# A change to a kernel

A Trainium2 kernel in raw Bass. Each change is traced through the code before it is run; then its result is given, and at the end why.

## The inputs

From the reference program:

~~~python
D_MODEL = 1024
BATCH = 1
SEQ = 256
DEPTH = 2
GRID_W = 64
CTX_LEN = 256
EPS = 1e-6
N_MOD = 6
HEAD_DIM = 64
N_Q_HEADS = 8
N_KV_HEADS = 2
Q_PER_KV = N_Q_HEADS // N_KV_HEADS
WINDOW = 128
ATTN_BLOCK = 128
BAND = 3 * ATTN_BLOCK
ROPE_BASE = 10000.0
FNET_GROUPS = 4
FNET_GROUP_DIM = 128
FNET_WIDTH = FNET_GROUPS * FNET_GROUP_DIM
HYENA_WIDTH = 512
HYENA_ORDER = 2
SHORT_CONV = 3
FILTER_EMB = 33
FILTER_BANDS = (FILTER_EMB - 1) // 2
FILTER_HIDDEN = 64
DECAY_TARGET = 1e-2
FAST_DECAY_PCT = 0.3
SLOW_DECAY_PCT = 1.5
ATTN_WIDTH = N_Q_HEADS * HEAD_DIM
KV_WIDTH = N_KV_HEADS * HEAD_DIM
N_BRANCHES = 3
Q_OFF = 0
K_OFF = Q_OFF + ATTN_WIDTH
V_OFF = K_OFF + KV_WIDTH
F_OFF = V_OFF + KV_WIDTH
H_OFF = F_OFF + FNET_WIDTH
G_OFF = H_OFF + (HYENA_ORDER + 1) * HYENA_WIDTH
IN_WIDTH = G_OFF + N_BRANCHES * D_MODEL
N_EXPERTS = 16
N_GROUPS = 4
EXPERTS_PER_GROUP = N_EXPERTS // N_GROUPS
TOP_K = 2
EXPERT_FF = 1024
EXPERT_BLOCK = 128
~~~

The reference program's inputs, by name, type and shape:

~~~text
x: float32 [1, 256, 1024]
c: float32 [1, 1024]
ctx: float32 [1, 256, 1024]
c_ctx: float32 [1024]
w_mod: float32 [2, 1024, 6144]
b_mod: float32 [2, 6144]
norm_mix: float32 [2, 1024]
norm_ffn: float32 [2, 1024]
w_in: float32 [2, 1024, 5888]
attn_sink: float32 [2, 8]
conv_w: float32 [2, 3, 1536]
conv_b: float32 [2, 1536]
filt_w1: float32 [2, 33, 64]
filt_b1: float32 [2, 64]
filt_freq: float32 [2, 64]
filt_w2: float32 [2, 64, 64]
filt_b2: float32 [2, 64]
filt_w3: float32 [2, 64, 2048]
hyena_bias: float32 [2, 2, 512]
w_branch_attn: float32 [2, 512, 1024]
w_branch_fnet: float32 [2, 512, 1024]
w_branch_hyena: float32 [2, 512, 1024]
w_out: float32 [2, 1024, 1024]
w_router: float32 [1024, 16]
b_router: float32 [16]
w_exp_gate: float32 [2, 16, 1024, 1024]
w_exp_up: float32 [2, 16, 1024, 1024]
w_exp_down: float32 [2, 16, 1024, 1024]
norm_final: float32 [1024]
~~~

## The kernel

This version passes the check below. Parts that the changes do not touch are left out, as marked.

~~~python
from contextlib import ExitStack
import concourse.bass as bass
from concourse import mybir
F32 = mybir.dt.float32
F32R = mybir.dt.float32r
I32 = mybir.dt.int32
ALU = mybir.AluOpType
ACT = mybir.ActivationFunctionType
AX = mybir.AxisListType
P = 128
D = 1024
KB = D // P
SEQ = 256
DEPTH = 2
HD = 64
# ... lines 16 to 19 left out
HY = 512
CH = 512
# ... lines 22 to 27 stand in the diff
ROWS_PER_PART = 64
OVER_BLOCKS = [3, 1]
# ... lines 30 to 38 left out
C_EXP = C_MASK + 2 * 512
C_END = C_EXP + 64
# ... lines 41 to 44 left out
    T = tokens_of(l)
    S = list(range(len(T) // 2))
# ... lines 47 to 91 left out
    for br in range(3):
# ... lines 93 to 110 left out
    return out
def filter_jobs(l, g):
# ... lines 113 to 129 stand in the diff
    taker = dict(jobs)
    DONE = {n: i + 1 for i, n in enumerate(order)}
    TAKEN, seen = {}, {"act": 0, "dve": 0}
    for n in order:
        seen[taker[n]] += 1
        TAKEN[n] = seen[taker[n]]
    def w_in(l, name, n, cols):
# ... lines 137 to 146 stand in the diff
        last = tokens_of(l)[-1]
        for c in ("v", "x1", "x2", "q", "kv", "f"):
            mix.append((("in", l, c), w_in(l, c, 0, 256 if c == "kv" else CH), ("in", l, c, 3 if c == "kv" else last)))
        for br, (g, wb) in enumerate((("ga", "w_branch_attn"), ("gf", "w_branch_fnet"), ("gh", "w_branch_hyena"))):
# ... lines 151 to 153 left out
        for n in range(2):
            mix.append((("o", l, n), A["w_out"][l, :, n * CH:(n + 1) * CH].rearrange("(k p) n -> p k n", p=P),
                        ("o", l, n, last)))
    slot_at, loads, base_loads, n_mix = {}, [0] * N_RAW, [], 0
# ... lines 158 to 171 stand in the diff
        def sb(name, shape, dt=F32):
            return ctx.enter_context(nc.sbuf_tensor(name, shape, dt))
        def sem(name):
            return ctx.enter_context(nc.semaphore(name))
        bank = [ctx.enter_context(nc.psum_tensor(f"bank{i}", [P, 512], F32)) for i in range(8)]
        ring_at = -(-nc.sbuf_base // 32) * 32
        ring = sb("ring", [P, 6 * SLOT])
# ... lines 179 to 181 left out
        hT = sb("hT", [P, KB, 512])
        work_at = -(-nc.sbuf_base // 32) * 32
        work = sb("work", [P, 8192])
        mixed_at = -(-nc.sbuf_base // 32) * 32
        mixed = sb("mixed", [P, 7168])
        const = sb("const", [P, C_END])
# ... lines 188 to 203 left out
        spectra = lent(6144, 5120).rearrange("p (o b n) -> p o b n", o=2, b=5)
# ... lines 205 to 207 left out
        out_tmp = lent(7680, 512)
# ... lines 209 to 224 stand in the diff
        hrow = work[:, 6144:8192].rearrange("p (i n) -> p i n", i=2)
        four = work[:, 0:1280]
        S_buf = work[:, 0:1024].rearrange("p (i n) -> p i n", i=2)
        P_buf = work[:, 1024:2048].rearrange("p (i n) -> p i n", i=2)
        PT = work[:, 2048:3072].rearrange("p (i k n) -> p i k n", i=2, k=4)
# ... lines 230 to 239 left out
        qT = mixed[:, 0:2048].rearrange("p (j n) -> p j n", j=4)
# ... lines 241 to 243 left out
        yaT = mixed[:, 3072:5120].rearrange("p (j n) -> p j n", j=4)
# ... lines 245 to 250 left out
        hT_flat = hT[:, :, :].rearrange("p k n -> p (k n)")
# ... lines 252 to 254 left out
        def parts(name, shape, at):
            return nc.alloc_sbuf_tensor_at(name, shape, F32R, offset=at)
        w_hi = parts("w_hi", [P, N_SPLIT, HALF], ring_at + 4 * M)
        w_lo = parts("w_lo", [P, N_SPLIT, HALF], ring_at + 4 * (M + N_SPLIT * HALF))
        hexpT_hi = parts("hexpT_hi", [P, 2, KB, P], hT_at)
# ... lines 260 to 265 stand in the diff
        m_lo = parts("m_lo", [P, 2 * SLOT], ring_at)
        hT_hi = parts("hT_hi", [P, KB, 512], hT_at)
        hT_lo = parts("hT_lo", [P, 4, KB, P], x_at)
        branch_hi = parts("branch_hi", [P, 4, 512], ring_at + 4 * (M + 4096))
        branch_lo = [parts(f"branch_lo{br}", [P, 4, 512], mixed_at + 4 * at) for br, at in enumerate((3072, 5120, 0))]
# ... lines 271 to 277 stand in the diff
        fcol = sb("fcol", [64, DEPTH, 3])
# ... lines 279 to 284 left out
        idx_tok = sb("idx_tok", [P, 2, 4], I32)
# ... lines 286 to 295 stand in the diff
        hp_dram = nc.dram_tensor("hp_dram", (DEPTH * 2, SEQ + 2, 3 * HY), F32, kind="Internal").ap()
        ys_dram = nc.dram_tensor("ys_dram", (P * NE, D), F32, kind="Internal").ap()
# ... lines 298 to 303 left out
        const_loaded = sem("const_loaded")
# ... lines 305 to 312 stand in the diff
        dve_step = sem("dve_step")
        act_step = sem("act_step")
        mod_stored = sem("mod_stored")
        zero_ready = sem("zero_ready")
        zero_stored = sem("zero_stored")
        ab_loaded = sem("ab_loaded")
        g_loaded = sem("g_loaded")
# ... lines 320 to 324 left out
        filt_loaded = sem("filt_loaded")
# ... lines 326 to 332 stand in the diff
        split_hi = sem("split_hi")
        split_lo = sem("split_lo")
        split_used = sem("split_used")
# ... lines 336 to 379 left out
        over = [{n: sem(f"over{l}_{n}") for n in ("w", "idx", "xs", "xt", "xe", "gu", "s", "h", "ht", "he", "d", "ys",
                                                  "st", "got", "pace")} for l in range(DEPTH)]
        ctx.enter_context(nc.allow_non_contiguous_dma(reason="small vectors laid along the partitions"))
# ... lines 383 to 389 stand in the diff
                return w[l, e, :, n * CH:(n + 1) * CH].rearrange("(k p) n -> p k n", p=P)
            return w[l, bass.ds(e, 1), :, n * CH:(n + 1) * CH].rearrange("o (k p) n -> p (o k) n", p=P)
# ... lines 392 to 398 left out
        def quarter(key, q):
            cols = 256 if key[0] == "in" and key[2] == "kv" else CH
            at = slot_at[key][0] * SLOT + q * 2 * cols
            return slice(at, at + 2 * cols), 2 * cols
# ... lines 403 to 419 left out
        def _(sp):
            owner = [None] * N_RAW
            def wait_place(i):
                if owner[i] is not None:
                    sp.wait_ge(owner[i][0], owner[i][1])
            def conv_loads(l, c):
                T = tokens_of(l)
                i = 3 * T_BEFORE[l] + c * len(T)
                for b in range(2):
                    sp.wait_ge(hp_stored[b], 16 * (i + len(T)) // 2)
# ... lines 430 to 436 stand in the diff
                    .then_inc(convw_loaded, 16)
                for tb in T:
                    if i >= 2:
                        sp.wait_ge(conv_done, i - 1)
                    for j in range(3):
                        r = (tb % 2) * P + j
# ... lines 443 to 448 stand in the diff
                while n < until:
                    key, src, last = mix[n]
# ... lines 451 to 456 left out
                    for half in range(2):
                        wait_place(2 * s + half)
                        part = slice(half * k2, (half + 1) * k2)
                        sp.dma_start(dst[:, part, :], src[:, part, :]).then_inc(slot_loaded[2 * s + half], 16)
# ... lines 461 to 468 stand in the diff
                def load(e, p):
# ... lines 470 to 509 left out
            sp.wait_ge(final_ready, 2)
            sp.dma_start(out[0, P:2 * P, :], final_rows[:, 1, :]).then_inc(out_stored, 16)
            sp.wait_ge(out_stored, 32)
        @block.gpsimd
        def _(pool):
# ... lines 515 to 534 stand in the diff
            for r in (0, SEQ + 1):
                pool.dma_start(hp_dram[:, r, :], zeros).then_inc(zero_stored, 16)
# ... lines 537 to 561 stand in the diff
                if l > 0:
                    pool.dma_start(B_bc, rows_of(l, 0)).then_inc(ab_loaded, 16)
# ... lines 564 to 582 stand in the diff
                    pool.wait_ge(rows_ready, ROWS_AT[l, 1] + k + 1)
# ... lines 584 to 655 left out
        def _(act):
            took = [0]
            def take(name):
# ... lines 659 to 672 stand in the diff
                    ready(k)
                    if k >= 2:
                        act.wait_ge(squared, SQUARES[ph] + k - 1)
                    nc.scalar.activation(hrow[:, k % 2, :], x[:, tb, :], ACT.Square,
                                         accum_out=stat[:, 0, k:k + 1]).then_inc(squared, 1)
            def root(ph, nt):
                act.wait_ge(var_ready, ph + 1)
                nc.scalar.activation(stat[:, 2, 0:nt], stat[:, 1, 0:nt], ACT.Sqrt).then_inc(root_ready, 1)
            def split_high(key):
                c = SPLIT_NO[key]
# ... lines 683 to 689 stand in the diff
                            act.wait_ge(mm_done, DONE[SPLIT[c - 1][1]])
                    cols, n = quarter(key, q)
                    nc.scalar.activation(m_hi[:, q, 0:n], ring[:, cols], ACT.Copy).then_inc(split_hi, 1)
# ... lines 693 to 699 stand in the diff
                for tb in tbs:
# ... lines 701 to 705 left out
            def filter_step(l, g):
                if g < 2:
                    act.wait_ge(sin_in, 2 * l + g + 1)
                    nc.scalar.activation(hid[0:64, 2 + g, :], hid[0:64, 0, :], ACT.Sin).then_inc(sin_out, 1)
                if g in (2, 4):
                    o = g // 4
                    if o:
                        act.wait_ge(mm_done, DONE[("fn", l, 0)])
                    for d in range(2):
# ... lines 715 to 734 stand in the diff
                if l:
                    squares(2 * l, range(4), lambda k: act.wait_ge(combined, T_BEFORE[l - 1] + k + 1))
                    root(2 * l, 4)
                for tb in range(4):
# ... lines 739 to 744 stand in the diff
                        next(ahead)
# ... lines 746 to 945 left out
        def _(dve):
            steps = [0]
            took = [0]
            def link(ins):
                steps[0] += 1
                ins.then_inc(dve_step, 1)
                dve.wait_ge(dve_step, steps[0])
            def take(name):
# ... lines 954 to 980 stand in the diff
                link(nc.vector.tensor_scalar(h1, h0, INV_2PI, MAGIC, ALU.mult, ALU.add))
# ... lines 982 to 987 left out
            def taps(l, o):
# ... lines 989 to 997 left out
                for tt in range(2):
                    link(TT(filt_pm[:, 0, tt, :], filt[:, 0, tt, :], filt[:, 1, tt, :], ALU.add))
                    ins = TT(filt_pm[:, 1, tt, :], filt[:, 0, tt, :], filt[:, 1, tt, :], ALU.subtract)
                    link(ins) if tt == 0 else ins.then_inc(pm_ready, 1)
                dve.wait_ge(pm_ready, 2 * l + o + 1)
            def tap_norm(l, o):
                b = take(("fn", l, o))
                nc.vector.reciprocal(rnorm, b[:, :]).then_inc(dve_took, 1)
# ... lines 1006 to 1012 stand in the diff
                    dve.wait_ge(dve_took, took[0])
            def filter_step(l, g):
                if g < 2:
                    hidden_layer(l, g)
                elif g == 2:
                    taps(l, 0)
                elif g in (3, 5):
                    tap_norm(l, g // 4)
                elif g == 4:
                    tap_spectra(l, 0)
                    taps(l, 1)
                else:
                    tap_spectra(l, 1)
            def inverse_rms(ph, tbs):
                nt = len(tbs)
                dve.wait_ge(squared, [4, 8, 12, 14, 16][ph])
                nc.vector.tensor_scalar(stat[:, 1, 0:nt], stat[:, 0, 0:nt], 1.0 / D, EPS, ALU.mult, ALU.add)\
                    .then_inc(var_ready, 1)
                dve.wait_ge(root_ready, ph + 1)
                link(nc.vector.reciprocal(stat[:, 3, 0:nt], stat[:, 2, 0:nt]))
                link(TT(stat[:, 4, 0:nt], stat[:, 3, 0:nt], stat[:, 3, 0:nt], ALU.mult))
                link(TT(stat[:, 4, 0:nt], stat[:, 4, 0:nt], stat[:, 1, 0:nt], ALU.mult))
                link(nc.vector.tensor_scalar(stat[:, 4, 0:nt], stat[:, 4, 0:nt], -0.5, 1.5, ALU.mult, ALU.add))
                link(TT(stat[:, 3, 0:nt], stat[:, 3, 0:nt], stat[:, 4, 0:nt], ALU.mult))
            def split_low(key):
                for q in range(4):
                    dve.wait_ge(split_hi, 4 * SPLIT_NO[key] + q + 1)
# ... lines 1040 to 1058 stand in the diff
                TT(lo[:, tb, 4 * half:4 * half + 4, :], b[:, :].rearrange("p (k n) -> p k n", k=4),
                   hT_hi[:, 4 * half:4 * half + 4, tb * P:(tb + 1) * P].bitcast(F32), ALU.subtract).then_inc(dve_took, 1)
            def low_rows(l, tb):
                if l and tb < 2:
                    dve.wait_ge(x_stored, 16 * (tb + 1))
                for half in range(2):
# ... lines 1065 to 1072 stand in the diff
                        dve.wait_ge(mm_done, DONE[("hT", l, p, tbs[k - 2], 1)])
                        if p == 1:
# ... lines 1075 to 1105 left out
            for l in range(DEPTH):
# ... lines 1107 to 1199 left out
                for o in range(2):
# ... lines 1201 to 1218 left out
                    for s in range(nt // 2):
                        for tt in range(2):
# ... lines 1221 to 1224 left out
                            TT(hy_tmp[:, tt, :], b[:, :], hy_tmp[:, tt, :], ALU.add).then_inc(dve_took, 1)
                            dve.wait_ge(dve_took, took[0])
# ... lines 1227 to 1242 stand in the diff
                        for tb in T:
# ... lines 1244 to 1450 left out
        def _(pe):
            at = [0]
# ... lines 1453 to 1486 stand in the diff
                    for tt in range(2):
                        b = begin("f3", l, o, d, tt)
                        mm(b[:, :], hid[0:64, 3, tt * P:(tt + 1) * P],
                           w3[:, (2 * o + d) * HY:(2 * o + d + 1) * HY], True, True).then_inc(mm_done, 1)
# ... lines 1491 to 1496 left out
            def tap_spectra(l, o):
                pe.wait_ge(pm_ready, 2 * l + o + 1)
                for k, (blk, sign) in enumerate(((FR0, 0), (FR1, 0), (FIZ, 1), (FI1, 1), (FRN, 0))):
                    b = begin("fk", l, o, k)
                    for tt in range(2):
                        ins = mm(b[:, :], dft[:, tt, blk, :], filt_pm[:, sign, tt, :], tt == 0, tt == 1)
# ... lines 1503 to 1509 stand in the diff
                    pe.wait_ge(sin_out, 2 * l + 1)
                    b = begin("fl", l, 2)
                    mm(b[0:64, 0:SEQ], w2, hid[0:64, 2, :], True, True).then_inc(mm_done, 1)
                elif g == 2:
                    taps(l, 0)
                elif g in (3, 5):
                    if l == 0 and g == 3:
                        pe.wait_ge(const_loaded, 16)
                    tap_norm(l, g // 4)
                elif g == 4:
                    tap_spectra(l, 0)
# ... lines 1521 to 1528 stand in the diff
                nt = len(T)
# ... lines 1530 to 1551 left out
                def project(key, names, tbs, lo=hT_lo, ready=None):
                    n0 = 4 * SPLIT_NO[key]
                    if ready is None:
                        banks = [begin(*n) for n in names]
                        for q in range(4):
# ... lines 1557 to 1562 stand in the diff
                        b = begin(*name)
                        for q in range(4):
                            pe.wait_ge(split_lo, n0 + q + 1)
# ... lines 1566 to 1653 left out
                for br in range(3):
# ... lines 1655 to 1657 left out
                    for n in range(2):
                        banks = [begin("b", l, br, n, tb) for tb in T]
                        for q in range(4):
# ... lines 1661 to 1664 left out
                            for b, tb in zip(banks, T):
# ... lines 1666 to 1668 left out
                                ins = mm(b[:, :], tl, wh, False, q == 3)
                                if q == 3:
# ... lines 1671 to 1676 stand in the diff
                        b = begin("mT", l, tb, half)
# ... lines 1678 to 1694 left out
                for k in range(nt):
                    ins = mm(b[:, 64:64 + NE], ones, sel[:, k, :], k == 0, k == nt - 1)
# ... lines 1697 to 1702 stand in the diff
                        pe.wait_ge(xs_loaded[par], 8 * Lb + 16 * (e // 2 + 1))
# ... lines 1704 to 1799 left out
    const = np.zeros((128, C_END), f32)
# ... lines 1801 to 1837 left out
    scale = 1.0 / math.sqrt(256 * 128)
# ... lines 1839 to 1847 left out
    feats = np.concatenate([tt[:, None], np.cos(arg), -np.sin(arg)], -1).T
    deltas = np.abs(np.linspace(math.log(1e-2) / 1.5, math.log(1e-2) / 0.3, 512, dtype=f32))
    dec = np.exp(-tt[:, None] * deltas)
    decay = np.zeros((128, 3, 512), f32)
    decay[:, 0], decay[:, 1], decay[:, 2] = dec[:128], dec[128:], dec[:128]
    decay[0, 2] = 0.0
# ... lines 1854 to 1874 left out
~~~

## The check

Each version is built for the chip and then run in the instruction-level simulator with its race detector on. The run must end, and the outputs must be finite and agree with the reference within bounds. A version can fail by a data race, a semaphore race, a deadlock, NaN or inf, wrong values, a read of memory that it has not written, or a refusal by the build. The simulator fills memory that was never written with NaN and refuses most reads of bytes that still belong to an earlier tile. The race detector takes semaphore waits and drains, with what follows from them, as order. Queue order serves between TensorE's matmuls and transposes, except in the row-tile case below; on another engine it does not order a compute instruction's write after an earlier compute instruction's read, whatever the distance. It also counts as data races, when nothing orders them, two engines on one PSUM bank and 32-partition quadrant, reads included; two matmuls from different row tiles of one tiling mode into one bank and quadrant; and two Pool instructions in which different Q7 cores both read or both write the same 16 partitions, the cores being counted from each operand's start partition. A wait on an engine's compute instruction covers its earlier compute instructions. Most reads of SBUF or PSUM bytes last written under another tensor's name are refused, padding included.

## Change 1, to the kernel above

~~~diff
--- before.py
+++ after.py
@@ -22,6 +22,9 @@
 SLOT = KB * CH
 HALF = SLOT // 2
 N_RAW, N_SPLIT = 6, 3
+N_BANK = 7
+MOD_BANK = 7
+UNIT = 4 * CH
 PER_EXPERT = 12
 PER_LAYER = PER_EXPERT * NE
 W_OFF = {"q": 0, "kv": 512, "f": 768, "v": 1280, "x1": 1792, "x2": 2304, "ga": 2816, "gf": 3840, "gh": 4864}
@@ -113,17 +116,21 @@
     taps = [[("f3", l, o, d, tt) for d in range(2) for tt in range(2)] for o in range(2)]
     spec = [[("fk", l, o, b) for b in range(5)] for o in range(2)]
     return [[("fl", l, 1)], [("fl", l, 2)], taps[0], [("fn", l, 0)], spec[0] + taps[1], [("fn", l, 1)], spec[1]][g]
-FILTER_AFTER = [[1, 2, 3, 5, 6, 8, 9], [2, 3, 4, 5, 6, 7, 8]]
-OPENING = []
-for _l in range(DEPTH):
-    for _c in range(12):
-        OPENING.append(("mod", _l, _c))
-        if _c in FILTER_AFTER[_l]:
-            OPENING.append(("filter", _l, FILTER_AFTER[_l].index(_c)))
+GROUPS = [(l, part) for l in range(DEPTH) for part in range(3)]
+SCALE_ROWS = [(2, 3), (), (0, 1)]
+BIAS_LOADS = [4 + len(SCALE_ROWS[part]) for _, part in GROUPS]
+UNITS_BEFORE = [0, KB, 5 * KB, 6 * KB]
+RIDES = [{(br, "g", k): 1 for br in range(3) for k in range(8)}
+         | {(br, "b", k): 1 for br in range(3) for k in (1, 3, 5)[:3 if br < 2 else 2]},
+         {(k // 8, "g", k % 8): 1 for k in range(2, 24, 3)}]
+OPENING = [("filter", 0, 0), ("unit", 0), ("unit", 1), ("filter", 0, 1), ("unit", 2), ("unit", 3), ("filter", 0, 2),
+           ("filter", 0, 3), ("unit", 4), ("unit", 5), ("filter", 0, 4), ("unit", 6), ("unit", 7), ("group", 0),
+           ("filter", 0, 5), ("filter", 0, 6)] + [("filter", 1, g) for g in range(7)]
 def hybrid_kernel(nc, A, out):
     jobs = []
-    for kind, l, i in OPENING:
-        jobs += [(n, "dve") for n in ([(kind, l, i)] if kind == "mod" else filter_jobs(l, i))]
+    for kind, *what in OPENING:
+        if kind == "filter":
+            jobs += [(n, "dve") for n in filter_jobs(*what)]
     for l in range(DEPTH):
         jobs += plan_jobs(l)
     order = [n for n, _ in jobs]
@@ -137,10 +144,6 @@
         o = W_OFF[name] + n * CH
         return A["w_in"][l, :, o:o + cols].rearrange("(k p) n -> p k n", p=P)
     mix = []
-    for l in range(DEPTH):
-        for c in range(12):
-            mix.append((("mod", l, c), A["w_mod"][l, :, c * CH:(c + 1) * CH].rearrange("(p k) n -> p k n", p=P),
-                        ("mod", l, c)))
     layer_start = []
     for l in range(DEPTH):
         layer_start.append(len(mix))
@@ -158,14 +161,14 @@
     for l in range(DEPTH):
         until = layer_start[l + 1] if l + 1 < DEPTH else len(mix)
         for key, _, _ in mix[n_mix:until]:
-            s = n_mix % 2 if key[0] == "mod" else (n_mix - layer_start[l]) % 2
+            s = (n_mix - layer_start[l]) % 2
             loads[2 * s] += 1
             loads[2 * s + 1] += 1
             slot_at[key] = (s, 16 * loads[2 * s])
             n_mix += 1
         base_loads.append(list(loads))
         loads = [x + PER_LAYER // N_RAW for x in loads]
-    SPLIT = [(key, last) for key, _, last in mix if key[0] in ("mod", "in", "g", "b", "o")]
+    SPLIT = [(key, last) for key, _, last in mix if key[0] in ("in", "g", "b", "o")]
     SPLIT_NO = {key: i for i, (key, _) in enumerate(SPLIT)}
     ctx = ExitStack()
     with ctx:
@@ -209,16 +212,14 @@
         hid = lent(11264, 1024).rearrange("p (i n) -> p i n", i=4)
         pq = lent(11264, 1024).rearrange("p (i n) -> p i n", i=2)
         hy_bias = lent(11264, 1024).rearrange("p (o n) -> p o n", o=2)
-        x_flat = x[:, :, :].rearrange("p t n -> p (t n)")
-        w3 = x_flat[0:64, 0:2048]
-        w1 = x_flat[0:33, 2048:2112]
-        w2 = x_flat[0:64, 2112:2176]
-        feats = x_flat[0:33, 2304:2560]
-        decay = x_flat[:, 2560:4096].rearrange("p (i n) -> p i n", i=3)
-        mod_rows = [work[0:2, 0:6 * D], mixed[0:2, 0:6 * D]]
-        zeros = work[0:4, 6144:6144 + 3 * HY]
-        rnorm = mixed[:, 6144:6656]
-        norm_rows = hT[0:2, :, :].rearrange("p k n -> p (k n)").rearrange("p (l i n) -> p l i n", l=2, i=2)
+        w3 = mixed[0:64, 0:2048]
+        w1 = mixed[0:33, 2048:2112]
+        w2 = mixed[0:64, 2112:2176]
+        zero_i = mixed[:, 2176:2176 + ROWS_PER_PART].bitcast(I32)
+        feats = mixed[0:33, 2304:2560]
+        decay = mixed[:, 2560:4096].rearrange("p (i n) -> p i n", i=3)
+        rnorm = mixed[:, 4096:4608]
+        zeros = mixed[0:4, 5632:5632 + 3 * HY]
         A_bc = work[:, 0:2048].rearrange("p (s n) -> p s n", s=2)
         B_bc = work[:, 2048:4096].rearrange("p (s n) -> p s n", s=2)
         G_bc = work[:, 4096:6144].rearrange("p (s n) -> p s n", s=2)
@@ -260,6 +261,10 @@
         hexpT_lo = parts("hexpT_lo", [P, 2, KB, P], hT_at + 4 * 2048)
         xsT_hi = parts("xsT_hi", [P, 2, KB, P], mixed_at + 4 * 2048)
         xsT_lo = parts("xsT_lo", [P, 2, KB, P], work_at)
+        unit_first = [ring[:, 3 * HALF:4 * HALF], work[:, 0:UNIT], work[:, UNIT:2 * UNIT], work[:, 2 * UNIT:3 * UNIT],
+                      hT_flat[:, 0:UNIT], hT_flat[:, UNIT:2 * UNIT], ring[:, 4 * HALF:5 * HALF],
+                      ring[:, 5 * HALF:6 * HALF]]
+        unit_ride = [work[:, 6144:6144 + UNIT], work[:, 0:UNIT], work[:, UNIT:2 * UNIT]]
         final_w = mixed[:, 2048:3072]
         final_rows = mixed[:, 0:2048].rearrange("p (i n) -> p i n", i=2)
         m_hi = parts("m_hi", [P, 4, 2 * CH], ring_at + 4 * 2 * SLOT)
@@ -271,7 +276,6 @@
         mT_lo = parts("mT_lo", [P, 4, KB, P], ring_at + 4 * M)
         c_raw = sb("c_raw", [P, 2, KB])
         c_act = sb("c_act", [P, KB, 2])
-        c_both = parts("c_both", [P, KB, 64], mixed_at + 4 * 6656)
         wr = sb("wr", [P, KB, NE])
         br_bc = sb("br_bc", [P, NE])
         sink = sb("sink", [P, DEPTH, NH])
@@ -286,10 +290,9 @@
         tok_id = sb("tok_id", [P, 4], I32)
         idx_exp = sb("idx_exp", [P, NE], I32)
         idx_over = sb("idx_over", [P, 1], I32)
-        zero_i = work[:, 7680:7680 + ROWS_PER_PART].bitcast(I32)
         most = sb("most", [P, 1], I32)
         pace = fcol[:, 0, 0:2]
-        idx_beyond = c_act[:, 0:4, :].rearrange("p k s -> p (k s)").rearrange("p (i t) -> p i t", i=2).bitcast(I32)
+        idx_beyond = c_raw[:, 0, :].rearrange("p (i t) -> p i t", i=2).bitcast(I32)
         spec_dram = nc.dram_tensor("spec_dram", (DEPTH, P, 2 * 5 * HY), F32, kind="Internal").ap()
         x_dram = nc.dram_tensor("x_dram", (P * 2, D), F32, kind="Internal").ap()
         mod_dram = nc.dram_tensor("mod_dram", (DEPTH, 2, 6, D), F32, kind="Internal").ap()
@@ -305,8 +308,11 @@
         small_loaded = sem("small_loaded")
         c_loaded = sem("c_loaded")
         c_ready = sem("c_ready")
-        c_low = sem("c_low")
-        c_cleared = sem("c_cleared")
+        unit_loaded = [sem(f"unit_loaded{i}") for i in range(KB)]
+        ride_loaded = [sem(f"ride_loaded{i}") for i in range(3)]
+        unit_used = sem("unit_used")
+        mod_bias_loaded = sem("mod_bias_loaded")
+        mod_made = sem("mod_made")
         mm_done = sem("mm_done")
         act_took = sem("act_took")
         dve_took = sem("dve_took")
@@ -326,7 +332,7 @@
         four_loaded = sem("four_loaded")
         bias_loaded = sem("bias_loaded")
         sin_in = sem("sin_in")
-        spec_stored = sem("spec_stored")
+        spec_stored = [sem(f"spec_stored{i}") for i in range(2)]
         spec_loaded = sem("spec_loaded")
         x_loaded = sem("x_loaded")
         x_stored = sem("x_stored")
@@ -383,7 +389,20 @@
         block = ctx.enter_context(nc.Block())
         T_BEFORE = [0, 4]
         ROWS_AT = {(0, 0): 0, (0, 1): 4, (1, 0): 8, (1, 1): 12}
-        N_SMALL = 16 * 9
+        N_SMALL = 16 * 4
+        def group_stage(g):
+            at = 2048 if g else 4608
+            return mixed[:, at:at + CH], mixed[:, at + CH:at + 2 * CH]
+        def unit_at(u):
+            if u < KB:
+                return unit_first[u], unit_loaded[u], 16
+            l = 0 if u < UNITS_BEFORE[2] else 1
+            b = (u - UNITS_BEFORE[l + 1]) % 3
+            earlier = -(-(UNITS_BEFORE[2] - KB - b) // 3) if l else 0
+            return unit_ride[b], ride_loaded[b], 16 * (earlier + (u - UNITS_BEFORE[l + 1]) // 3 + 1)
+        def unit_src(u):
+            l, part = GROUPS[u // KB]
+            return A["w_mod"][l, :, part * UNIT:(part + 1) * UNIT].rearrange("(p k) n -> p k n", p=P)[:, u % KB, :]
         def expert_w(l, name, e, n):
             w = A[name]
             if isinstance(e, int):
@@ -430,7 +449,8 @@
                 if c > 0:
                     sp.wait_ge(conv_done, i)
                 elif l == 0:
-                    sp.wait_ge(mod_stored, 16 * DEPTH)
+                    sp.wait_ge(mod_stored, 64)
+                    sp.wait_ge(zero_stored, 64)
                 sp.dma_start(conv_w[:, 0:3, :], A["conv_w"][l, :, c * HY:(c + 1) * HY].partition_broadcast(P))\
                     .then_inc(convw_loaded, 16)
                 sp.dma_start(conv_w[:, 3, :], A["conv_b"][l, c * HY:(c + 1) * HY].partition_broadcast(P))\
@@ -443,6 +463,12 @@
                         sp.dma_start(stage[:, i % 2, j, :], hp_dram[2 * l + tb // 2, r:r + P, c * HY:(c + 1) * HY])\
                             .then_inc(stage_loaded[i % 2], 16)
                     i += 1
+            for u in range(KB):
+                dst, loaded, _ = unit_at(u)
+                sp.dma_start(dst, unit_src(u)).then_inc(loaded, 16)
+                if u == 3:
+                    sp.dma_start(const[:, :], A["k_const"]).then_inc(const_loaded, 16)
+            owner[3] = (unit_used, 1)
             n = 0
             for l in range(DEPTH):
                 until = layer_start[l + 1] if l + 1 < DEPTH else len(mix)
@@ -461,8 +487,6 @@
                         owner[2 * s + half] = (mm_done, DONE[last])
                     if key in SPLIT_NO and src.shape[-1] >= CH:
                         owner[2 * s] = (split_used, 3 * SPLIT_NO[key] + 2)
-                    if n == 1:
-                        sp.dma_start(const[:, :], A["k_const"]).then_inc(const_loaded, 16)
                     n += 1
                     if key[0] == "in" and key[2] in ("x2", "q", "kv"):
                         conv_loads(key[1], ("x2", "q", "kv").index(key[2]))
@@ -515,20 +539,47 @@
             def rows_of(l, j):
                 return mod_dram[l, :, j, :].partition_broadcast(P)
             small = [
-                (mod_rows[0], A["b_mod"][0].partition_broadcast(2)),
-                (mod_rows[1], A["b_mod"][1].partition_broadcast(2)),
-                (norm_rows[:, :, 0, :], A["norm_mix"].partition_broadcast(2)),
-                (norm_rows[:, :, 1, :], A["norm_ffn"].partition_broadcast(2)),
                 (wr[:, :, :], A["w_router"].rearrange("(k p) e -> p k e", p=P)),
                 (br_bc[:, :], A["b_router"].partition_broadcast(P)),
                 (sink[:, :, :], A["attn_sink"].partition_broadcast(P)),
                 (tok_id[:, :], A["k_tok"]),
-                (fcol[:, :, 0], A["filt_b1"].rearrange("l h -> h l")),
             ]
+            def filter_weights(l):
+                for dst, src in ((w1, A["filt_w1"][l]), (w2, A["filt_w2"][l]), (feats, A["k_feats"]), (w3, A["filt_w3"][l]),
+                                 (decay, A["k_decay"].rearrange("p (i n) -> p i n", i=3))):
+                    pool.dma_start(dst, src).then_inc(filt_loaded, 16)
+            def bias_rows(g):
+                l, part = GROUPS[g]
+                bias, scale = group_stage(g)
+                for j in range(4):
+                    c = 4 * part + j
+                    pool.dma_start(bias[32 * j:32 * j + 2, :], A["b_mod"][l, c * CH:(c + 1) * CH].partition_broadcast(2))\
+                        .then_inc(mod_bias_loaded, 16)
+                    if j in SCALE_ROWS[part]:
+                        norm_g = A["norm_ffn" if part else "norm_mix"][l, (c % 2) * CH:(c % 2 + 1) * CH]
+                        pool.dma_start(scale[32 * j:32 * j + 2, :], norm_g.partition_broadcast(2))\
+                            .then_inc(mod_bias_loaded, 16)
+            def store_group(g):
+                l, part = GROUPS[g]
+                pool.wait_ge(mod_made, 4 * (g + 1))
+                for j in range(4):
+                    c = 4 * part + j
+                    pool.dma_start(mod_dram[l, :, c // 2, (c % 2) * CH:(c % 2 + 1) * CH],
+                                   group_stage(g)[0][32 * j:32 * j + 2, :]).then_inc(mod_stored, 16)
+            def load_unit(l, u):
+                dst, loaded, _ = unit_at(u)
+                if u >= UNITS_BEFORE[l + 1] + 3:
+                    pool.wait_ge(unit_used, u - 2)
+                pool.dma_start(dst, unit_src(u)).then_inc(loaded, 16)
+            pool.dma_start(fcol[:, :, 0], A["filt_b1"].rearrange("l h -> h l")).then_inc(filt_loaded, 16)
+            pool.dma_start(fcol[:, :, 1], A["filt_freq"].rearrange("l h -> h l")).then_inc(filt_loaded, 16)
+            pool.dma_start(fcol[:, :, 2], A["filt_b2"].rearrange("l h -> h l")).then_inc(filt_loaded, 16)
+            filter_weights(0)
+            pool.dma_start(x[:, 0:2, :], A["x"][0].rearrange("(t p) n -> p t n", p=P)).then_inc(x_loaded, 16)
+            pool.dma_start(x[:, 2:4, :], A["ctx"][0].rearrange("(t p) n -> p t n", p=P)).then_inc(x_loaded, 16)
+            bias_rows(0)
             for dst, src in small:
                 pool.dma_start(dst, src).then_inc(small_loaded, 16)
-            pool.dma_start(fcol[:, :, 1], A["filt_freq"].rearrange("l h -> h l")).then_inc(filt_loaded, 16)
-            pool.dma_start(fcol[:, :, 2], A["filt_b2"].rearrange("l h -> h l")).then_inc(filt_loaded, 16)
             pool.memset(zeros, 0.0).then_inc(zero_ready, 1)
             pool.memset(zero_i, 0).then_inc(zero_ready, 1)
             pool.wait_ge(zero_ready, 2)
@@ -537,25 +588,17 @@
             for l in range(DEPTH):
                 pool.dma_start(row_tok_of[l].rearrange("(p m) o -> p (m o)", p=P), zero_i).then_inc(zero_stored, 16)
             pool.wait_ge(zero_stored, 16 * 4)
+            store_group(0)
+            pool.wait_ge(dve_took, TAKEN[("f3", 0, 1, 1, 1)])
+            filter_weights(1)
+            pool.wait_ge(mod_stored, 64)
+            pool.dma_start(B_bc, rows_of(0, 0)).then_inc(ab_loaded, 16)
+            pool.dma_start(A_bc, rows_of(0, 1)).then_inc(ab_loaded, 16)
             for l in range(DEPTH):
-                if l > 0:
-                    pool.wait_ge(dve_took, TAKEN[("f3", l - 1, 1, 1, 1)])
-                for dst, src in ((w1, A["filt_w1"][l]), (w2, A["filt_w2"][l]), (w3, A["filt_w3"][l]),
-                                 (feats, A["k_feats"]), (decay, A["k_decay"].rearrange("p (i n) -> p i n", i=3))):
-                    pool.dma_start(dst, src).then_inc(filt_loaded, 16)
-                if l == 1:
-                    pool.dma_start(B_bc, rows_of(0, 0)).then_inc(ab_loaded, 16)
-                    pool.dma_start(A_bc, rows_of(0, 1)).then_inc(ab_loaded, 16)
                 for o in range(2):
                     pool.wait_ge(dve_took, TAKEN[("fk", l, o, 4)])
                     pool.dma_start(spec_dram[l, :, o * 5 * HY:(o + 1) * 5 * HY],
-                                   spectra[:, o, :, :].rearrange("p b n -> p (b n)")).then_inc(spec_stored, 16)
-                if l == DEPTH - 1:
-                    pool.dma_start(x[:, 0:2, :], A["x"][0].rearrange("(t p) n -> p t n", p=P)).then_inc(x_loaded, 16)
-                    pool.dma_start(x[:, 2:4, :], A["ctx"][0].rearrange("(t p) n -> p t n", p=P)).then_inc(x_loaded, 16)
-                pool.wait_ge(dve_took, TAKEN[("mod", l, 11)])
-                pool.dma_start(mod_dram[l].rearrange("s j n -> s (j n)"), mod_rows[l]).then_inc(mod_stored, 16)
-                pool.wait_ge(mod_stored, 16 * (l + 1))
+                                   spectra[:, o, :, :].rearrange("p b n -> p (b n)")).then_inc(spec_stored[o], 16)
             for l in range(DEPTH):
                 T = tokens_of(l)
                 Lb = NE * l
@@ -564,19 +607,40 @@
                     pool.dma_start(A_bc, rows_of(l, 1)).then_inc(ab_loaded, 16)
                 pool.wait_ge(conv_done, 3 * (T_BEFORE[l] + len(T)))
                 pool.dma_start(four, A["k_four"]).then_inc(four_loaded, 16)
+                if l == 0:
+                    for o in range(2):
+                        pool.wait_ge(spec_stored[o], 16 * DEPTH)
                 pool.dma_start(spectra.rearrange("p o b n -> p (o b n)"), spec_dram[l]).then_inc(spec_loaded, 16)
+                u0, u1 = UNITS_BEFORE[l + 1], UNITS_BEFORE[l + 2]
+                pool.wait_ge(mm_done, DONE[("qT", l, T[-1])])
+                load_unit(l, u0)
                 pool.wait_ge(mm_done, DONE[("fy", l, len(T) // 2 - 1, 3)])
                 pool.dma_start(hy_bias, A["hyena_bias"][l].partition_broadcast(P)).then_inc(bias_loaded, 16)
+                pool.wait_ge(mm_done, DONE[("yaT", l, T[-1])])
+                bias_rows(u0 // KB)
                 pool.wait_ge(y_ready, 2 * (T_BEFORE[l] + len(T)))
-                pool.dma_start(G_bc, rows_of(l, 2)).then_inc(g_loaded, 16)
                 pool.wait_ge(mm_done, DONE[("c", l, 1, len(T) // 2 - 1, 1)])
-                pool.dma_start(B_bc, rows_of(l, 3)).then_inc(ab_loaded, 16)
-                pool.dma_start(A_bc, rows_of(l, 4)).then_inc(ab_loaded, 16)
+                if l:
+                    pool.dma_start(G_bc, rows_of(l, 2)).then_inc(g_loaded, 16)
+                for u in range(u0 + 1, u1):
+                    load_unit(l, u)
+                    if u > u0 + KB and u % KB == 2:
+                        store_group(u // KB - 1)
+                    if u > u0 + KB and u % KB == 3:
+                        pool.wait_ge(mod_stored, 64 * (u // KB))
+                        bias_rows(u // KB)
+                        if l == 0 and u // KB == 2:
+                            pool.dma_start(G_bc, rows_of(l, 2)).then_inc(g_loaded, 16)
                 pool.wait_ge(mm_done, DONE[("g", l, 2, 1, T[-1])])
                 x_src = A["x"][0] if l == 0 else x_dram
                 pool.dma_start(x[:, 0:2, :], x_src.rearrange("(t p) n -> p t n", p=P)).then_inc(x_loaded, 16)
                 if len(T) > 2:
                     pool.dma_start(x[:, 2:4, :], A["ctx"][0].rearrange("(t p) n -> p t n", p=P)).then_inc(x_loaded, 16)
+                pool.wait_ge(unit_used, u1)
+                store_group(u1 // KB - 1)
+                pool.wait_ge(mod_stored, 64 * (u1 // KB))
+                pool.dma_start(B_bc, rows_of(l, 3)).then_inc(ab_loaded, 16)
+                pool.dma_start(A_bc, rows_of(l, 4)).then_inc(ab_loaded, 16)
                 pool.wait_ge(dve_took, TAKEN[("o", l, 1, T[-1])])
                 pool.dma_start(G_bc, rows_of(l, 5)).then_inc(g_loaded, 16)
                 for k, tb in enumerate(T):
@@ -659,14 +723,11 @@
                 assert taker[name] == "act" and TAKEN[name] == took[0] + 1, name
                 took[0] += 1
                 act.wait_ge(mm_done, DONE[name])
-                return bank[(DONE[name] - 1) % 8]
+                return bank[(DONE[name] - 1) % N_BANK]
             act.dma_start(c_raw[:, 0, :], A["c"].rearrange("o (p k) -> p (o k)", p=P)).then_inc(c_loaded, 16)
             act.dma_start(c_raw[:, 1, :], A["c_ctx"].rearrange("(p k) -> p k", p=P)).then_inc(c_loaded, 16)
             act.wait_ge(c_loaded, 32)
             nc.scalar.activation(c_act[:, :, :], c_raw[:, :, :].rearrange("p s k -> p k s"), ACT.Silu).then_inc(c_ready, 1)
-            act.wait_ge(c_ready, 1)
-            act.wait_ge(c_cleared, 1)
-            nc.scalar.activation(c_both[:, :, 0:2], c_act[:, :, :], ACT.Copy).then_inc(c_ready, 1)
             SQUARES = [0, 4, 8, 12, 14]
             def squares(ph, tbs, ready):
                 for k, tb in enumerate(tbs):
@@ -683,7 +744,9 @@
                 s, v = slot_at[key]
                 for q in range(4):
                     act.wait_ge(slot_loaded[2 * s + q // 2], v)
-                    if c:
+                    if c == 0:
+                        act.wait_ge(unit_used, KB)
+                    else:
                         if q < 3:
                             act.wait_ge(split_used, 3 * (c - 1) + q + 1)
                         else:
@@ -693,7 +756,7 @@
                     yield
             def high_parts(l, tb, half, name, out_sem):
                 act.wait_ge(mm_done, DONE[name])
-                b = bank[(DONE[name] - 1) % 8]
+                b = bank[(DONE[name] - 1) % N_BANK]
                 nc.scalar.activation(hT_hi[:, 4 * half:4 * half + 4, tb * P:(tb + 1) * P],
                                      b[:, :].rearrange("p (k n) -> p k n", k=4), ACT.Copy).then_inc(out_sem, 1)
             def transposed(l, ph, tbs):
@@ -715,20 +778,15 @@
                         for tt in range(2):
                             act.wait_ge(dve_took, TAKEN[("f3", l, o, d, tt)])
                             nc.scalar.activation(filt_abs[:, d, tt, :], filt[:, d, tt, :], ACT.Abs).then_inc(abs_ready, 1)
-            for _ in split_high(("mod", 0, 0)):
-                pass
-            for kind, l, i in OPENING:
+            for kind, *what in OPENING:
                 if kind == "filter":
-                    filter_step(l, i)
-                elif (l, i) == (DEPTH - 1, 11):
-                    root(0, 4)
-                    for _ in split_high(("in", 0, "v")):
-                        pass
-                else:
-                    if (l, i) == (DEPTH - 1, 10):
+                    filter_step(*what)
+                    if what == [0, 4]:
                         squares(0, range(4), lambda k: act.wait_ge(x_loaded, 32))
-                    for _ in split_high(("mod", l, i + 1) if i < 11 else ("mod", l + 1, 0)):
-                        pass
+                    if what == [0, 6]:
+                        for _ in split_high(("in", 0, "v")):
+                            pass
+            root(0, 4)
             for l in range(DEPTH):
                 T = tokens_of(l)
                 Lb = NE * l
@@ -739,6 +797,8 @@
                     for half in range(2):
                         high_parts(l, tb, half, ("hT", l, 0, tb, half), hT_high)
                 i = 3 * T_BEFORE[l]
+                if l == 0:
+                    act.wait_ge(spec_stored[0], 16 * DEPTH)
                 for c, name in enumerate(("v", "x1", "x2")):
                     ahead = split_high(("in", l, ("x1", "x2", "q")[c]))
                     for _ in range(3):
@@ -954,27 +1014,27 @@
                 assert taker[name] == "dve" and TAKEN[name] == took[0] + 1, name
                 took[0] += 1
                 dve.wait_ge(mm_done, DONE[name])
-                return bank[(DONE[name] - 1) % 8]
+                return bank[(DONE[name] - 1) % N_BANK]
             def TT(o, a, b, op):
                 return nc.vector.tensor_tensor(o, a, b, op)
-            nc.vector.memset(c_both[:, :, :].bitcast(F32), 0.0).then_inc(c_cleared, 1)
-            dve.wait_ge(c_ready, 2)
-            TT(c_both[:, :, 32:34], c_act[:, :, :], c_both[:, :, 0:2].bitcast(F32), ALU.subtract).then_inc(c_low, 1)
-            def modulation(l, c):
-                take_row = take(("mod", l, c))
-                row = mod_rows[l][:, c * CH:(c + 1) * CH]
-                link(TT(row, take_row[0:2, :], row, ALU.add))
-                TT(row, take_row[32:34, :], row, ALU.add).then_inc(dve_took, 1)
-                dve.wait_ge(dve_took, took[0])
-                if c in (2, 3, 8, 9):
-                    link(nc.vector.scalar_tensor_tensor(out=row, in0=row, scalar=1.0,
-                                                        in1=norm_rows[:, l, c // 6, (c % 2) * CH:(c % 2 + 1) * CH],
-                                                        op0=ALU.add, op1=ALU.mult))
+            def modulation(g):
+                part = GROUPS[g][1]
+                rows, scale = group_stage(g)
+                dve.wait_ge(unit_used, KB * (g + 1))
+                dve.wait_ge(mod_bias_loaded, 16 * sum(BIAS_LOADS[:g + 1]))
+                for j in range(4):
+                    at = slice(32 * j, 32 * j + 2)
+                    ins = TT(rows[at, :], bank[MOD_BANK][at, :], rows[at, :], ALU.add)
+                    if j in SCALE_ROWS[part]:
+                        link(ins)
+                        ins = nc.vector.scalar_tensor_tensor(out=rows[at, :], in0=rows[at, :], scalar=1.0,
+                                                             in1=scale[at, :], op0=ALU.add, op1=ALU.mult)
+                    ins.then_inc(mod_made, 1)
             def hidden_layer(l, n):
                 b = take(("fl", l, n + 1))
                 h0, h1 = hid[0:64, 0, :], hid[0:64, 1, :]
                 if n == 0:
-                    dve.wait_ge(filt_loaded, 16 * (7 + 5 * l))
+                    dve.wait_ge(filt_loaded, 16 * (8 + 5 * l))
                 nc.vector.tensor_scalar(h0, b[0:64, 0:SEQ], fcol[:, l, 2 * n:2 * n + 1], fcol[:, l, 1:2],
                                         ALU.add, ALU.mult).then_inc(dve_took, 1)
                 dve.wait_ge(dve_took, took[0])
@@ -1006,7 +1066,7 @@
                 dve.wait_ge(dve_took, took[0])
             def tap_spectra(l, o):
                 if l:
-                    dve.wait_ge(spec_stored, 16 * (o + 1))
+                    dve.wait_ge(spec_stored[o], 16)
                 for k in range(5):
                     b = take(("fk", l, o, k))
                     TT(spectra[:, o, k, :], b[:, :], rnorm, ALU.mult).then_inc(dve_took, 1)
@@ -1040,19 +1100,12 @@
                     cols, n = quarter(key, q)
                     TT(m_lo[:, cols], ring[:, cols], m_hi[:, q, 0:n].bitcast(F32), ALU.subtract).then_inc(split_lo, 1)
                     yield
-            for _ in split_low(("mod", 0, 0)):
-                pass
+            for kind, *what in OPENING:
+                if kind == "filter":
+                    filter_step(*what)
+                elif kind == "group":
+                    modulation(*what)
             dve.wait_ge(small_loaded, N_SMALL)
-            for kind, l, i in OPENING:
-                if kind == "filter":
-                    filter_step(l, i)
-                    continue
-                if (l, i) != (DEPTH - 1, 11):
-                    for _ in split_low(("mod", l, i + 1) if i < 11 else ("mod", l + 1, 0)):
-                        pass
-                else:
-                    inverse_rms(0, range(4))
-                modulation(l, i)
             def low_parts(l, tb, half, name, lo, in_sem, v):
                 b = take(name)
                 dve.wait_ge(in_sem, v)
@@ -1065,8 +1118,7 @@
                     low_parts(l, tb, half, ("hT", l, 0, tb, half), hT_lo, hT_high, 8 * l + 2 * tb + half + 1)
             def norm(l, p, tbs):
                 ph = 2 * l + p
-                if ph:
-                    inverse_rms(ph, tbs)
+                inverse_rms(ph, tbs)
                 dve.wait_ge(ab_loaded, 32 * (ph + 1))
                 for k, tb in enumerate(tbs):
                     if k >= 2:
@@ -1227,16 +1279,24 @@
                             TT(y, hy_tmp[:, tt, :], z[:, tb, 1 + o, :], ALU.mult).then_inc(y_ready, 1)
                         dve.wait_ge(y_ready, 2 * T_BEFORE[l] + o * nt + 2 * (s + 1))
                 for br in range(3):
-                    for _ in split_low(("g", l, br, 1)):
-                        pass
+                    for q, _ in enumerate(split_low(("g", l, br, 1))):
+                        if (l, br, q) == (0, 2, 1):
+                            modulation(3)
                     w = nt * P
                     dve.wait_ge(branch_high, 3 * l + br + 1)
                     TT(branch_lo[br][:, :, 0:w], branch_T[br][:, :, 0:w], branch_hi[:, :, 0:w].bitcast(F32),
                        ALU.subtract).then_inc(branch_low, 1)
-                    for _ in split_low(("b", l, br)):
-                        pass
+                    for q, _ in enumerate(split_low(("b", l, br))):
+                        if (l, br, q) == (0, 1, 0):
+                            modulation(2)
+                    if (l, br) == (0, 0):
+                        modulation(1)
+                    if (l, br) == (1, 2):
+                        modulation(5)
                     low = split_low(("g", l, br + 1, 0) if br < 2 else ("o", l, 0))
                     for n in range(2):
+                        if n and (l, br) == (0, 2):
+                            modulation(4)
                         if n:
                             for _ in range(3):
                                 next(low)
@@ -1453,34 +1513,36 @@
             def begin(*name):
                 i = at[0]
                 assert order[i] == name, (order[i], name)
-                if i >= 8:
-                    old = order[i - 8]
+                if i >= N_BANK:
+                    old = order[i - N_BANK]
                     pe.wait_ge(act_took if taker[old] == "act" else dve_took, TAKEN[old])
                 at[0] += 1
-                return bank[i % 8]
+                return bank[i % N_BANK]
             def mm(o, a, b, first, last):
                 return nc.tensor.matmul(o, a, b, start=first, stop=last)
             def turn(dst, src, n):
                 for j in range(n):
                     ins = nc.tensor.transpose(dst[:, j * P:(j + 1) * P], src[:, j * P:(j + 1) * P], ident)
                 return ins
-            pe.wait_ge(c_low, 1)
-            def modulation(l, c):
-                key = ("mod", l, c)
-                b = begin(*key)
-                for q in range(4):
-                    pe.wait_ge(split_lo, 4 * SPLIT_NO[key] + q + 1)
-                    at, _ = quarter(key, q)
-                    for k in range(2):
-                        kk = 2 * q + k
-                        wh = m_hi[:, q, k * CH:(k + 1) * CH]
-                        wl = m_lo[:, at.start + k * CH:at.start + (k + 1) * CH]
-                        mm(b[0:64, :], c_both[:, kk, :], wh, kk == 0, False)
-                        ins = mm(b[0:64, :], c_both[:, kk, :], wl, False, kk == KB - 1)
-                    if q < 3:
-                        ins.then_inc(split_used, 1)
-                    else:
-                        ins.then_inc(mm_done, 1)
+            unit = [0]
+            def modulation():
+                u = unit[0]
+                unit[0] += 1
+                g, k = u // KB, u % KB
+                src, loaded, v = unit_at(u)
+                if u == 0:
+                    pe.wait_ge(c_ready, 1)
+                if k == 0 and g:
+                    pe.wait_ge(mod_made, 4 * g)
+                pe.wait_ge(loaded, v)
+                for j in range(4):
+                    ins = nc.tensor.matmul(bank[MOD_BANK][32 * j:32 * j + 2, :], c_act[:, k, :],
+                                           src[:, j * CH:(j + 1) * CH], start=k == 0, stop=k == KB - 1,
+                                           tile_position=(0, 32 * j))
+                ins.then_inc(unit_used, 1)
+            def ride(l, br, kind, at):
+                if (br, kind, at) in RIDES[l]:
+                    modulation()
             def taps(l, o):
                 pe.wait_ge(sin_out, 2 * l + 2)
                 for d in range(2):
@@ -1503,7 +1565,7 @@
                     ins.then_inc(mm_done, 1)
             def filter_step(l, g):
                 if g == 0:
-                    pe.wait_ge(filt_loaded, 16 * (7 + 5 * l))
+                    pe.wait_ge(filt_loaded, 16 * (8 + 5 * l))
                     b = begin("fl", l, 1)
                     mm(b[0:64, 0:SEQ], w1, feats, True, True).then_inc(mm_done, 1)
                 elif g == 1:
@@ -1521,8 +1583,11 @@
                     taps(l, 1)
                 else:
                     tap_spectra(l, 1)
-            for kind, l, i in OPENING:
-                modulation(l, i) if kind == "mod" else filter_step(l, i)
+            for kind, *what in OPENING:
+                if kind == "unit":
+                    modulation()
+                elif kind == "filter":
+                    filter_step(*what)
             pe.wait_ge(small_loaded, N_SMALL)
             for l in range(DEPTH):
                 T = tokens_of(l)
@@ -1557,6 +1622,8 @@
                             pe.wait_ge(split_lo, n0 + q + 1)
                             for b, tb in zip(banks, tbs):
                                 part_products(b, lo, tb, key, q, tb == tbs[-1])
+                            if key[0] == "g":
+                                ride(l, key[2], "g", 4 * key[3] + q)
                         return
                     for name, tb in zip(names, tbs):
                         pe.wait_ge(dve_took, TAKEN[ready(tb)])
@@ -1671,6 +1738,7 @@
                                     ins.then_inc(mm_done, 1)
                             if q < 3 and n == 1:
                                 ins.then_inc(split_used, 1)
+                            ride(l, br, "b", 4 * n + q)
                 for k, tb in enumerate(T):
                     pe.wait_ge(merged_ready, 2 * T_BEFORE[l] + nt + k + 1)
                     for half in range(2):
@@ -1697,6 +1765,7 @@
                 ins.then_inc(mm_done, 1)
                 pe.wait_ge(act_took, TAKEN[("r", l, T[-1])])
                 pe.wait_ge(dve_took, TAKEN[("cnt", l)])
+                pe.wait_ge(mod_made, 4 * UNITS_BEFORE[l + 2] // KB)
                 Wb = l * PER_LAYER
                 def turn_xs(e, par):
                     if isinstance(e, int):
~~~

### Trace

1. The diff in order:
 - Constants: `N_BANK = 7`, `MOD_BANK = 7`, `UNIT = 2048`, `GROUPS`, `RIDES`, new `OPENING`. "mod" jobs leave `order`, `mix` and `SPLIT`.
 - Filter weights, `zeros` and `zero_i` move to `mixed`, and `rnorm` moves within it. `unit_first` and `unit_ride` views are added. `c_both` goes. `idx_beyond` moves from `c_act` to `c_raw`.
 - Semaphores `unit_loaded`, `ride_loaded`, `unit_used`, `mod_bias_loaded` and `mod_made` are added; `spec_stored` becomes two.
 - SP loads eight units and `const`, and changes the `conv_loads` waits.
 - Pool gains bias loads, group stores, unit loads, an early `x` load, and a later `G_bc`, `A_bc`, `B_bc`.
 - ACT waits on `unit_used` and `spec_stored[0]`. DVE gets `modulation(g)`. PE gets column-tiled unit matmuls and rides.

2. Unit counts. `UNITS_BEFORE = [0, 8, 40, 48]`. `RIDES[0]` has 24 "g" entries and 3+3+2 "b" entries, 32 in all, so units 8..39. `RIDES[1]` is `range(2, 24, 3)`, 8 entries, units 40..47. With the opening's 8, all 48 are used.

3. `unit_at` values. In layer 0, slot b is (u-8)%3. In layer 1, `earlier` is ceil(32/3)=11, ceil(31/3)=11 and 30/3=10 for b = 0, 1, 2. The real counts (0,3..30; 1,4..31; 2,5..29) are 11, 11 and 10. Unit 40 waits 16*12. These agree.

4. Slot reuse. `load_unit` waits `unit_used >= u - 2` from the fourth on. Unit 11 waits for 9 uses, so unit 8 in the same buffer has been read. One load per ride semaphore is outstanding.

5. Are the unit matmuls legal? The output is `bank[7][32j:32j+2]` at `tile_position=(0, 32*j)`, with stationary `c_act[:, k, :]` [128,2] and 512 fp32 moving columns, one bank. The Trainium skill (TensorE) has the column tile follow the output's start partition. All four share row tile 0 and use different quadrants. `start=k == 0` clears bits only in the written quadrant, per the PSUM page, so the four groups do not harm each other. Interleaved matmuls use banks 0..6.

6. Bank 7 between PE and DVE. DVE waits `unit_used, KB*(g+1)`; PE's next group waits `mod_made, 4*g`; DVE raises `mod_made` four times per group, with `link` ahead of the scale step. Before the experts PE waits 4*40//8 = 20, then 24. Ordered.

7. Layout in `mixed`: w3 0:2048, w1 to 2112, w2 to 2176, zero_i 2176:2240, feats 2304:2560, decay 2560:4096, rnorm 4096:4608, group 0 stage 4608:5632, zeros 5632:7168. No overlap, and 7168 is the end. `idx_beyond` takes 8 elements of `c_raw[:, 0, :]`, whose last use precedes `c_ready`.

8. Ring aliasing. Unit 0 is half 3, guarded by `owner[3] = (unit_used, 1)`. Units 6 and 7 lie under `m_hi`; ACT's first split waits `unit_used, KB`, which also precedes hT_hi writes over units 4 and 5. `A_bc` and `B_bc` over units 1 and 2 follow `mod_stored` 64, hence `mod_made` and `unit_used` 8.

9. Does PE deadlock at group starts in layer 0? Branch 0 rides 8..18, branch 1 19..29, branch 2 30..39.
 - Unit 16 (b, k=1) needs `modulation(1)`, which DVE reaches after `split_low(("b",0,0))`; that needs only the g chunk's uses.
 - Unit 24 (br 1, g k=5) needs `modulation(2)`, placed after the first b quarter. That quarter needs split use 0 of the g chunk, made before ride k=4. On DVE this closes; ACT's order there is left out.
 - Unit 32 (br 2, g k=2) needs `modulation(3)`, after quarter 1 of `("g",0,2,1)`, which needs uses 0 and 1 of chunk 0, already issued.
 - `modulation(4)` needs unit 39, at b k=3, before PE begins n=1.
 The printed lines close.

10. Pool's part of that chain. At u=18 it stores group 1 after loading 18; at u=19 it waits 128 and loads bias 2, then `G_bc` (j=2, chunks 4 and 5, group 1). Groups 2 and 3 are stored at 26 and 34, group 4 after `unit_used` 40, with wait 320. Rows 3 belong to group 1, rows 4 and 5 to group 2. Bias 4 comes at u=35 and is needed by unit 39's group. Layer 1 stores group 5 with 384. No cycle.

11. Values. `SCALE_ROWS` gives chunks 2, 3, 8, 9 as before; norm choice and half agree. `w_mod` rows use `(p k)`, as does `c_raw`. `filt_loaded` is 3+5 = 8, then 13 loads. `BIAS_LOADS` is 6, 4, 6 and matches the DMAs.

12. Seven banks. With g0, g1, b0, b1 of four each, the last b1 needs b0[0] taken, and the next g0[3] needs b1[0] taken. DVE takes b1 after three low quarters that need only b's n=1 uses. No cycle there. Other multi-bank groups are left out.

13. Who now holds `spectra` until its layer-1 store ends? Before, x loads and `mod_stored` came after those stores on Pool, though no wait named them. Now x and group 0 come earlier. ACT waits `spec_stored[0], 32`, covering 6144:8704. Pool waits both before reloading. Does SP's `stage` or `conv_w` load overlap 8704:11264? SP waits `hp_stored`, `mod_stored` 64 and `zero_stored` 64, none of which implies `spec_stored[1]` 32. The definitions of `stage` and `conv_w` are left out, so this stays open. The skill says DMAs on one engine or queue do not order one another's completion.

14. Ride buffers. `unit_ride[0]` is `hrow`, loaded after the last qT, beyond the norm's reads. The others reuse A/B places after the same `("c", ...)` wait as before. Bias rows sit at 2048:3072, between `branch_lo[2]` (0:2048) and `branch_lo[0]` (from 3072), after yaT. Later hrow squares follow the o jobs and so the rides.

15. Forecast: counts, rides, banks and aliases close on the printed lines. The riskiest new order is the second half of the spectra store against SP's conv loads, which would be a data race if they share bytes; after that, PE's stall at unit 24. For bank 7, the riskiest printed access, `pe.wait_ge(mod_made, 4 * g)` closes it. A pass is more likely than not.

Verdict before the run: it passes the check (chance of passing: 64 in 100).

### Result

The version passed the check. It also gave the right result on a Trainium2 chip.

## Why change 1 passed

A near version failed with a data race:

~~~text
RaceCondition: Single-core race (core 0)
WRITE(ring) without proper synchronization with prior op READ(ring) that updates spec_stored0 to 32, but this WRITE only waited on spec_stored0 >= 16. The prior op is SDMA packets on SWDGE queue 0 (qPoolDynamic) engines 0,1,2,3,4,5,6,7,8,9,10,11,12,13,14,15 (#37 on engine 0).
Prior Instruction I-768 :  PL DMACopy wait:S[dve_took]>=34 out=[dt.float32@spec_dram_set+655360:[[5120, 128], [1, 2560]]] in=[dt.float32@ring_set+18432:[[24576, 128], [1, 2560]]] queue=qPoolDynamic mode=Copy oob_is_err=True cce_op=AluOpType.bypass single_packet=False ant_dge_precooked=False  update:S[spec_stored0]+=16
[cut]
~~~

From that version to this one (the hunks that bear on the fault; 4 others are left out):

~~~diff
--- before.py
+++ after.py
@@ -605,8 +608,11 @@
                 pool.wait_ge(conv_done, 3 * (T_BEFORE[l] + len(T)))
                 pool.dma_start(four, A["k_four"]).then_inc(four_loaded, 16)
+                if l == 0:
+                    for o in range(2):
+                        pool.wait_ge(spec_stored[o], 16 * DEPTH)
                 pool.dma_start(spectra.rearrange("p o b n -> p (o b n)"), spec_dram[l]).then_inc(spec_loaded, 16)
                 u0, u1 = UNITS_BEFORE[l + 1], UNITS_BEFORE[l + 2]
                 pool.wait_ge(mm_done, DONE[("qT", l, T[-1])])
-                load_unit(u0)
+                load_unit(l, u0)
                 pool.wait_ge(mm_done, DONE[("fy", l, len(T) // 2 - 1, 3)])
                 pool.dma_start(hy_bias, A["hyena_bias"][l].partition_broadcast(P)).then_inc(bias_loaded, 16)
@@ -792,4 +798,6 @@
                         high_parts(l, tb, half, ("hT", l, 0, tb, half), hT_high)
                 i = 3 * T_BEFORE[l]
+                if l == 0:
+                    act.wait_ge(spec_stored[0], 16 * DEPTH)
                 for c, name in enumerate(("v", "x1", "x2")):
                     ahead = split_high(("in", l, ("x1", "x2", "q")[c]))
~~~

The easiest place to break is the layer-1 store of the first half of `spectra`, issued late on the Pool queue. The change no longer puts the opening's `x` loads and last `mod_dram` store after it, so later writers of those ring bytes need another wait.

The near version shows this. I-768 waits `S[dve_took]>=34`, which recounts to `("fk", 1, 0, 4)`: 22 DVE takes in layer 0 plus 12. It reads ring from 18432 into `spec_dram_set+655360`, and 655360 is 128 × 5120: layer 1, half 0. The racing write knew only `spec_stored0 >= 16`, likely inherited from `dve.wait_ge(spec_stored[o], 16)`, which covers layer 0's store alone.

The repair is `act.wait_ge(spec_stored[0], 16 * DEPTH)`, plus Pool's `pool.wait_ge(spec_stored[o], 16 * DEPTH)` for both halves before `spectra` is reloaded. 32 means that both stores have landed.

The message cuts off the writer, so its engine is not named; ACT is likely, since its added wait covers half 0 alone. The rule is the message's, and the DMA page agrees: only the full completion count shows that a transfer is done.

The trace in hindsight. Step 13 decided it: it found that the layer-1 stores lost their followers on Pool and quoted both `spec_stored` repairs, and step 15 ranked the second half of that store as the riskiest new order, though the near version failed on the first half.

Step 9, "that needs only the g chunk's uses", is false: each of ACT's quarters also waits `slot_loaded`. Step 12, "need only b's n=1 uses", leaves out the same `slot_loaded` wait.

The other counts hold: 32 + 8 rides, 11/11/10, 320 and 384.

The pass settles step 13's open doubt about SP against the second half, for the simulator; the chip's right result is a separate run. Steps 9, 12 and 13 rested partly on left-out lines: ACT's order, `plan_jobs`, and the places of `stage` and `conv_w`.

To carry over. When a change moves DMAs and waits that used to follow an outgoing store on the same queue, check that each later writer of the stored buffer is still ordered after that store's completion, the last layer's included, and not only after an earlier layer's.
